# A change to a kernel

A Trainium2 kernel in raw Bass. Each change is traced through the code before it is run; then its result is given, and at the end why.

## The inputs

From the reference program:

~~~python
D_MODEL = 1024
BATCH = 1
SEQ = 256
DEPTH = 2
CHUNK = 64
PE_DIM = 256
EPS = 1e-6
M_HEADS = 4
M_DK = 256
M_DV = 256
M_QK = M_HEADS * M_DK
M_V = M_HEADS * M_DV
CONV_K = 4
R_HEADS = 4
R_DK = 256
R_DV = 512
R_QK = R_HEADS * R_DK
R_V = R_HEADS * R_DV
ROPE_BASE = 10000.0
D_FF = 4 * D_MODEL
IN_SIZES = (M_QK, M_QK, M_V, M_V, M_HEADS, M_HEADS, R_QK, R_QK, R_V, R_V, D_MODEL, D_MODEL)
N_IN = M_QK * 2 + M_V * 2 + M_HEADS * 2 + R_QK * 2 + R_V * 2 + D_MODEL * 2
F_GATE_OFFSET = M_QK * 2 + M_V * 2 + M_HEADS
GLA_HEADS = 4
GLA_VW = D_MODEL // 2
GLA_DV = GLA_VW // GLA_HEADS
GLA_KW = GLA_VW // 2
GLA_DK = GLA_KW // GLA_HEADS
GLA_LORA = 16
GLA_TAU = 16.0
GLA_CHUNK = 64
RWKV_W = D_MODEL - GLA_VW
RWKV_HEAD = 64
RWKV_HEADS = RWKV_W // RWKV_HEAD
RWKV_W_LORA = 32
RWKV_A_LORA = 32
RWKV_G_LORA = 96
RWKV_LNX_EPS = 64e-5
ATT_HEADS = 8
ATT_HEAD = D_MODEL // ATT_HEADS
IDX_HEADS = 8
IDX_DIM = 64
TOPK_MAX = 256
Q_BLOCK = 128
ROPE_THETA = 10000.0
NEG = -1e30
def setup_inputs(seed=0):
    out = dict(first_inputs(seed))
    for name, value in second_inputs(seed + 1).items():
        if name != "x":
            out[name + "_2"] = value
    return out
def setup_inputs(seed=0):
    import zlib
    import numpy as np
    out = dict(_drawn_inputs(seed))
    spreads = {}
    factors = {'conv_b': 5.812,
     'norm3_g': 3.933,
     'gla_a_b_2': 4.439,
     'gla_norm_g_2': 4.668,
     'rwkv_w2_2': 8.0,
     'rwkv_a0_2': 3.334,
     'rwkv_lnx_g_2': 2.856,
     'rwkv_lnx_b_2': 5.013}
    for name, (base, spread) in spreads.items():
        noise = np.random.default_rng([zlib.crc32(name.encode()), seed]).standard_normal(out[name].shape)
        drawn = base * np.exp(spread * noise) if base else spread * noise
        out[name] = __import__('jax').numpy.asarray(drawn.astype(out[name].dtype))
    for name, factor in factors.items():
        out[name] = (out[name] * factor).astype(out[name].dtype)
    return out
~~~

## The kernel

This version passes the check below. Parts that the changes do not touch are left out, as marked.

~~~python
from contextlib import ExitStack
import numpy as np
import concourse.bass as bass
from concourse import mybir
F32 = mybir.dt.float32
F32R = mybir.dt.float32r
U32 = mybir.dt.uint32
ALU = mybir.AluOpType
ACT = mybir.ActivationFunctionType
AXX = mybir.AxisListType.X
P = 128
D = 1024
S = 256
TT = S // P
KD = D // P
LAYERS = 2
CW = 512
KB = 4
TW = KB * CW
RAW = 4
SPLIT = 2
# ... lines 22 to 69 left out
CHUNK_T = 64
# ... lines 71 to 95 left out
KEYS, PH, PK = 128, 8, 16
JH = KEYS // 2
PAIRS = JH // 2
GT = 4
HOT = 3
# ... lines 101 to 113 left out
UNITS = 2 * KD
GROUPS_IN = {}
_g = 0
for _p in range(FIRST_GATED, LAST_GATED + 1):
    _units = (7, UNITS - 1) if _p == FIRST_GATED else (3, 9) if _p == LAST_GATED else (4, 9, UNITS - 1)
# ... lines 119 to 121 left out
PAIRS_BEFORE = {_h: _p + (_u == UNITS - 1) for _p in GROUPS_IN for _u, _h in GROUPS_IN[_p]}
# ... lines 123 to 125 left out
def mid_groups(p):
    return [g for u, g in GROUPS_IN.get(p, ()) if u < UNITS - 1]
def end_groups(p):
    return [g for u, g in GROUPS_IN.get(p, ()) if u == UNITS - 1]
# ... lines 130 to 168 left out
HALVES = tuple(slice(t * P, (t + 1) * P) for t in range(TT))
FT = EW // P
# ... lines 171 to 192 left out
class Order:
    def __init__(self, eng, own):
        self.eng, self.own, self.count = eng, own, {}
    def __call__(self, ins, signal=None):
        s = self.own if signal is None else signal
        self.count[s] = self.count.get(s, 0) + 1
        ins.then_inc(s, 1)
        self.eng.wait_ge(s, self.count[s])
    def also(self, ins):
        self.count[self.own] = self.count.get(self.own, 0) + 1
        ins.then_inc(self.own, 1)
    def done(self, signal):
# ... lines 205 to 208 left out
class Common:
    def __init__(self, nc, ctx, weights):
        def sb(name, shape, dt=F32):
            return ctx.enter_context(nc.sbuf_tensor(name, shape, dt))
        def sem(name):
            return ctx.enter_context(nc.semaphore(name))
# ... lines 215 to 217 left out
        self.w_hi = sb("w_hi", [P, SPLIT, TW], F32R)
        self.w_lo = sb("w_lo", [P, SPLIT, TW], F32R)
        self.x = sb("x", [P, TT, D])
        self.act_hi = sb("act_hi", [P, KD, S], F32R)
        self.act_lo = sb("act_lo", [P, KD, S], F32R)
        self.ident = self.lead[:, 0:P]
        self.small = self.lead[:, P:P + SMALL]
        self.const_lead = self.lead[:, P + SMALL:P + SMALL + CONSTS_B - CONST_LEAD]
        self.psum = [ctx.enter_context(nc.psum_tensor(f"bank{b}", [P, CW], F32)) for b in range(8)]
# ... lines 227 to 238 stand in the diff
        return ctx.enter_context(nc.semaphore(name))
    memory = ExitStack()
    const_a = sb("const_a", [P, CONSTS_A], F32, memory)
    def cst(name):
        first, n = CONST_A[name]
        return const_a[:, first:first + n]
    eps_sb = sb("eps_sb", [P, 1], F32, memory)
    eps = eps_sb[:, :]
# ... lines 247 to 342 left out
    with nc.Block() as block:
        @block.sync
        def _(sp):
# ... lines 346 to 348 left out
            with sp.Fori(1, LAYERS * TILES_A // RAW + 1) as n:
                for r in range(RAW):
                    sp.wait_ge(lo_ready, n * RAW + (r - RAW + 1))
# ... lines 352 to 373 left out
                        pool.dma_start(pt_sb, p_t[layer]).then_inc(pe_loaded, 16)
                    pool.dma_start(row[:, r % RROW, :], rows[layer, r].partition_broadcast(P)).then_inc(row_loaded[r % RROW], 16)
            for r in range(2):
                wait_read(pool, ROW_CHUNK[ROWS_A - RROW + r], LAYERS - 1)
            pool.dma_start(row[:, 0:2, :].rearrange("p a n -> p (a n)"), final_row.partition_broadcast(P)).then_inc(final_loaded, 16)
        def row_slot(name, i, k=0):
            r = ROW_OF[name, i] + k
            return row[:, r % RROW, :], row_loaded[r % RROW], 16 * (r // RROW + 1)
        @block.tensor
# ... lines 383 to 389 stand in the diff
                return nc.tensor.matmul(dst, ll, rh, start=False, stop=last)
            wide_ident = ident.unsqueeze(1).broadcast_to([P, CW // P, P])
            def warm(bank, n):
                for _ in range(n):
                    nc.tensor.matmul(psum[bank][:, :], ident, wide_ident, start=True, stop=True)
            def natural(base, k0, c, per, hi, lo, ready, tiles, half):
                for j in range(per) if tiles is None else tiles:
                    k = k0 + j
                    pe.wait_ge(hi_ready, base + (k + 1))
                    apart = half is not None and j == per - 1
                    for group in [(t,) for t in range(TT)] if apart else [tuple(range(TT))]:
                        for kk in range(KB):
                            ki, ws = j * KB + kk, slice(kk * CW, (kk + 1) * CW)
                            if ready is not None and 0 in group:
# ... lines 404 to 410 stand in the diff
                            for t in group:
                                last = nc.tensor.matmul(psum[2 * (c % 2) + t][:, :], hi[:, ki, t * P:(t + 1) * P], w_lo[:, k % SPLIT, ws],
                                                        start=False, stop=ki == per * KB - 1)
                        if apart and 0 in group:
                            last.then_inc(half, 1)
                    last.then_inc(tile_used, 1)
            def featured(base, k0, c, hi, lo, ready):
                for j in range(2):
                    k = k0 + j
                    pe.wait_ge(hi_ready, base + (k + 1))
                    order = [(kk, f) for f in range(4) for kk in range(KB)] if ready is None else [(kk, f) for kk in range(KB) for f in range(4)]
                    for kk, f in order:
                        if ready is not None and f == 0:
                            ready(j, kk)
# ... lines 425 to 431 stand in the diff
                        dst = psum[2 * (c % 2) + f // 2][:, (f % 2) * S:(f % 2 + 1) * S]
                        last = nc.tensor.matmul(dst, w_lo[:, k % SPLIT, ws], hi[:, ki, :], start=False, stop=ki == KD - 1 and f % 2 == 1)
                    last.then_inc(tile_used, 1)
            def transposes(src, blocks, first=0):
                for b in range(first // 2, (first + blocks) // 2):
                    for k in (2 * b, 2 * b + 1):
                        for t in range(TT):
                            last = nc.tensor.transpose(psum[4 + b][:, (k % 2) * S + t * P:(k % 2) * S + (t + 1) * P],
# ... lines 440 to 442 left out
            for layer in range(LAYERS):
# ... lines 444 to 447 left out
                def nat(name, i, hi, lo, ready=None, tiles=None, half=None, warmth=0):
                    if tiles is None or 0 in tiles:
                        bank_free(CHUNK[name, i])
                        warm(2 * (CHUNK[name, i] % 2), warmth)
                    natural(base, TILE[name, i], CHUNK[name, i], PER_CHUNK[name], hi, lo, ready, tiles, half)
                def feat(name, i, hi, lo, ready=None):
                    bank_free(CHUNK[name, i])
                    featured(base, TILE[name, i], CHUNK[name, i], hi, lo, ready)
# ... lines 456 to 469 left out
                def input_gates(j, kk):
# ... lines 471 to 474 left out
                    for t in range(TT):
                        for k in range(KD):
                            ts = slice(t * P, (t + 1) * P)
                            last = mm3(psum[6][:, t * 8:t * 8 + 8], act_hi[:, k, ts], act_lo[:, k, ts], gw_hi[:, k, :],
                                       gw_lo[:, k, :], k == 0, k == KD - 1)
                    last.then_inc(gate_mm, 1)
                feat("mqk", 0, act_hi, act_lo, input_gates)
                feat("mqk", 1, act_hi, act_lo)
# ... lines 483 to 489 left out
                feat("mqk", 2, act_hi, act_lo)
# ... lines 491 to 494 left out
                feat("mqk", 3, act_hi, act_lo)
# ... lines 496 to 504 left out
                nat("mv", 0, act_hi, act_lo)
                nat("mv", 1, act_hi, act_lo)
# ... lines 507 to 542 left out
                attend(0, MDV + 1, lambda t, h: val_m[:, t, h, :], mqk_ready, CHUNK["mv", 1], my_read,
                       lambda i, j: nat("mo", i, act_hi, act_lo, tiles=(j,)), warmth=2)
                nat("gm", 0, act_hi, act_lo)
                nat("gm", 1, act_hi, act_lo, tiles=(0,), warmth=3)
                pe.wait_ge(y_ready, 2 + layer * A_LAYER["y_ready"])
                transposes(lambda k, t: y[:, t, k * P:(k + 1) * P], KD)
                nat("gm", 1, act_hi, act_lo, tiles=(1,))
                nat("bm", 0, mix_hi, mix_lo, by_bank(T_YM), warmth=1)
                nat("bm", 1, mix_hi, mix_lo)
                for i in range(4):
                    feat("rqk", i, act_hi, act_lo)
                for i in range(4):
                    nat("rv", i, act_hi, act_lo)
                attend(HEADS, RDV, lambda t, h: val_r[:, t, h * RDV:(h + 1) * RDV], rqk_ready, CHUNK["rv", 3], ry_read,
                       lambda i, j: nat("rg", i, act_hi, act_lo, tiles=(j,)))
                nat("rg", 2, act_hi, act_lo)
                nat("rg", 3, act_hi, act_lo, warmth=3)
                nat("gr", 0, act_hi, act_lo)
                pe.wait_ge(y_ready, 6 + layer * A_LAYER["y_ready"])
                transposes(lambda k, t: y[:, t, k * P:(k + 1) * P], KD)
                nat("gr", 1, act_hi, act_lo)
# ... lines 564 to 577 left out
                for half, (one, two) in enumerate((("ffa1", "ffa2"), ("ffb1", "ffb2"))):
                    for i in range(4):
                        feat(one, i, act_hi, act_lo, by_bank(T_H2) if half == 0 and i == 0 else None)
# ... lines 581 to 587 left out
                nat("peg", 0, act_hi, act_lo, by_bank(T_H3))
# ... lines 589 to 594 left out
                last.then_inc(pe_mm, 1)
                nat("peg", 1, act_hi, act_lo, half=half_done)
                wait_read(pe, CHUNK["peg", 0], layer)
                warm(2 * (CHUNK["peg", 0] % 2), 4 if layer else 3)
            pe.wait_ge(x_ready, 1)
            for k in range(KD):
                nc.tensor.transpose(psum[4 + k // 2][:, (k % 2) * S:(k % 2) * S + P], x[:, 0, k * P:(k + 1) * P], ident)
        @block.scalar
        def _(act):
# ... lines 604 to 610 stand in the diff
                if n:
                    act.wait_ge(front_added, n)
                else:
                    act.wait_ge(eps_ready, 1)
                    act.wait_ge(x_loaded, 16)
                for t in range(TT):
                    do(nc.scalar.activation(junk[:, 0:CW], x[:, t, 0:CW], ACT.Square, accum_out=front[:, t:t + 1]))
                do(nc.scalar.activation(front_eps[:, :], front[:, :], ACT.Identity, bias=eps, scale=1.0 / D))
            def rest_squares(n, t):
# ... lines 620 to 630 left out
            for layer in range(LAYERS):
# ... lines 632 to 635 left out
                def taken(name, i):
                    act.wait_ge(tile_used, base + (TILE[name, i] + PER_CHUNK[name]))
                def norm(i):
# ... lines 639 to 647 left out
                    for b in range(KD // 2):
                        act.wait_ge(trans_done, first + b + 1 + layer * A_LAYER["trans_done"])
                        for k in (2 * b, 2 * b + 1):
                            ins = nc.scalar.activation(act_hi[:, k, :], psum[4 + b][:, (k % 2) * S:(k % 2 + 1) * S], ACT.Copy,
                                                       scale=col[:, g0 + k:g0 + k + 1])
                            do(ins, t_hi if k % 2 else None)
# ... lines 654 to 718 left out
                def gates(name, i, func, dst, src=None):
                    stream(name, i)
                    wait_read(act, CHUNK[name, i], layer)
                    do(nc.scalar.activation(dst, pre[:, :, :] if src is None else src, func), gated)
# ... lines 723 to 798 left out
                        else:
                            taken("peg", i)
                        do(nc.scalar.activation(gate[:, t, i * CW:(i + 1) * CW], psum[2 * (c % 2) + t][:, :], ACT.Sigmoid), gated)
                        if i and t == 0:
                            rest_squares(n, 0)
                root(0)
                rest_squares(n, 1)
                root(1)
        @block.vector
# ... lines 808 to 813 stand in the diff
            V.memset(eps, EPS).then_inc(eps_ready, 1)
            for layer in range(LAYERS):
                base = layer * TILES_A
                def stream(name, i, left=0):
                    for j in range(PER_CHUNK[name] - left):
                        split_lo(base, TILE[name, i] + j + SPLIT)
                def taken(name, i):
                    dve.wait_ge(tile_used, base + (TILE[name, i] + PER_CHUNK[name]))
                def row_of(name, i, k=0):
# ... lines 823 to 825 left out
                def norm(i, name=None):
                    if i:
# ... lines 828 to 833 left out
                        do.done(read_dve)
# ... lines 835 to 847 left out
                    for b in range(KD // 2):
                        dve.wait_ge(t_hi, first + b + 1 + layer * A_LAYER["t_hi"])
                        for k in (2 * b, 2 * b + 1):
                            do(V.scalar_tensor_tensor(out=act_lo[:, k, :], in0=psum[4 + b][:, (k % 2) * S:(k % 2 + 1) * S],
# ... lines 852 to 872 left out
                def convolve(i, a):
                    dve.wait_ge(tap_ready, 2 * i + a + 1 + layer * A_LAYER["tap_ready"])
                    for j in range(1, 4):
                        for f in (2 * a, 2 * a + 1):
                            w = COL["convw"] + 16 * j + 4 * i + f
                            ins = V.scalar_tensor_tensor(out=conv[:, f, :], in0=shifted[:, f, j:j + S], scalar=col[:, w:w + 1],
                                                         in1=conv[:, f, :], op0=ALU.mult, op1=ALU.add)
                            do(ins, conv_done if j == 3 and f % 2 else None)
# ... lines 881 to 910 left out
                for h in range(HEADS):
                    m = psum[4 + h // 2][:, (h % 2) * S:(h % 2 + 1) * S]
                    for b, t, masked in ((0, 0, 1), (1, 1, 0), (2, 1, 1)):
                        dst, src = decayed[:, h, b, :], m[:, t * P:(t + 1) * P]
                        ins = V.tensor_tensor(dst, src, cst("mask"), ALU.add) if masked else V.tensor_copy(dst, src)
                        do(ins, mmask_ready if b == 2 else None)
# ... lines 917 to 992 left out
                for i in range(2):
# ... lines 994 to 996 left out
                    for t in range(TT):
                        cs = slice(i * CW, (i + 1) * CW)
                        do(V.tensor_tensor(merged[:, t, cs], psum[2 * (CHUNK["bm", i] % 2) + t][:, :], gate[:, t, cs], ALU.mult), read_dve if t else None)
# ... lines 1000 to 1055 left out
                for i in range(2):
# ... lines 1057 to 1061 left out
                    for t in range(TT):
                        cs = slice(i * CW, (i + 1) * CW)
                        do(V.tensor_tensor(pre[:, t, :], psum[2 * (CHUNK["br", i] % 2) + t][:, :], gate[:, t, cs], ALU.mult), read_dve if t else None)
                        do(V.tensor_tensor(merged[:, t, cs], merged[:, t, cs], pre[:, t, :], ALU.add), merged_ready if t else None)
                split_lo(base, TILE["out", 0] + 1)
                mixed(T_MG, 0, (2, 3))
                def add(name, i, t, signal):
                    cs = slice(i * CW, (i + 1) * CW)
                    do(V.tensor_tensor(x[:, t, cs], x[:, t, cs], psum[2 * (CHUNK[name, i] % 2) + t][:, :], ALU.add), signal)
# ... lines 1071 to 1080 left out
                for half, (one, two) in enumerate((("ffa1", "ffa2"), ("ffb1", "ffb2"))):
# ... lines 1082 to 1087 left out
                    for i in range(2):
                        last = half and i
                        stream(two, i, left=3 if last else 0)
                        if half:
                            r = row_of(two, i)
                            for t in range(TT):
                                cs = slice(i * CW, (i + 1) * CW)
                                do(V.tensor_tensor(x[:, t, cs], x[:, t, cs], r, ALU.add))
# ... lines 1096 to 1103 left out
                for i in range(2):
# ... lines 1105 to 1107 left out
                    for t in range(TT):
                        dve.wait_ge(gated, 10 + TT * i + t + 1 + layer * A_LAYER["gated"])
                        cs = slice(i * CW, (i + 1) * CW)
                        do(V.tensor_tensor(pre[:, t, :], psum[4 + 2 * i + t][:, :], gate[:, t, cs], ALU.mult))
                        do(V.tensor_tensor(x[:, t, cs], x[:, t, cs], pre[:, t, :], ALU.add), half_added if i else None)
                    do.done(read_dve)
                    if i == 0:
                        dve.sem_inc(front_added, 1)
            dve.wait_ge(final_loaded, 16)
            for t in range(TT):
                dve.wait_ge(std_ready, TT * 3 * LAYERS + t + 1)
                do(V.reciprocal(rstd[:, t:t + 1], rstd[:, t:t + 1]))
                do(V.scalar_tensor_tensor(out=x[:, t, :], in0=x[:, t, :], scalar=rstd[:, t:t + 1], in1=row[:, 0:2, :].rearrange("p a n -> p (a n)"),
                                          op0=ALU.mult, op1=ALU.mult), x_ready)
    memory.close()
# ... lines 1123 to 1128 stand in the diff
        return stack.enter_context(nc.sbuf_tensor(name, shape, dt))
    def sem(name):
        return ctx.enter_context(nc.semaphore(name))
    const_rest = sb("const_rest", [P, CONST_LEAD - CONST_EVEN])
    small, const_lead = m.small, m.const_lead
    def cst(name):
        first, n = CONST_B[name]
        if first < CONST_EVEN:
            return const_even[:, first:first + n]
# ... lines 1138 to 1258 left out
    c_lo = sb("c_lo", [P, 2, 2 * S], F32R, summing)
# ... lines 1260 to 1269 left out
    before = {}
    holder = {}
    for _k in range(total):
        places = [_k - base - uv for uv in PEER_UV if 0 <= _k - base - uv < TRIPLE]
        buffer[_k] = places[0] % 3 if places else _k % SPLIT
        before[_k] = holder.get(buffer[_k])
        holder[buffer[_k]] = _k
    def hi_of(k):
        return w_hi3[:, :] if buffer[k] == SPLIT else w_hi[:, buffer[k], :]
# ... lines 1279 to 1324 left out
    def wait_lo(eng, k):
        by_pool, count = LO_COUNT[k - base] if k >= base else (False, k + 1)
        eng.wait_ge(lo_pool if by_pool else lo_ready, count)
# ... lines 1328 to 1358 left out
    def _(pool):
        pool.dma_start(side_raw[:, :, :], side_w).then_inc(side_loaded, 16)
        pool.dma_start(const_even[:, :], consts_b[:, 0:CONST_EVEN]).then_inc(b_const, 16)
        pool.dma_start(const_rest[:, :], consts_b[:, CONST_EVEN:CONST_LEAD]).then_inc(b_const, 16)
        pool.dma_start(const_lead, consts_b[:, CONST_LEAD:CONSTS_B]).then_inc(b_const, 16)
        pool.dma_start(lora[:, :], lora_w).then_inc(even_loaded, 16)
        pool.dma_start(ecol[:, :], ecols).then_inc(even_loaded, 16)
        pool.dma_start(erow[:, :], erows.partition_broadcast(P)).then_inc(even_loaded, 16)
        def ln_load(n):
            pool.dma_start(ln_rows_at[n][:, 0, :], ln_rows[2 * n].partition_broadcast(P)).then_inc(ln_loaded, 16)
# ... lines 1369 to 1374 stand in the diff
            lo(base + k)
        pool.wait_ge(tr_lo, 8)
        ln_load(0)
        pool.dma_start(keys_sb, keys[0]).then_inc(keys_loaded, 16)
        def peer_layer(layer):
            first, g0 = base + PEER_UV[layer], GROUPS * layer
            def weigh(g):
                pool.wait_ge(hot_eq, g0 + g + 1)
                at = hot_j[:, g % HOT, :, :]
                nc.gpsimd.tensor_tensor(at, at, ijg[:, 2, g * GT:(g + 1) * GT].unsqueeze(2).broadcast_to([P, GT, KEYS]), ALU.mult).then_inc(hot_ready, 1)
            for q in range(FIRST_GATED):
                if q in LO_BY_POOL:
                    lo(first + q)
            for g in range(HOT):
                weigh(g)
            for p in range(FIRST_GATED, LAST_GATED + 1):
# ... lines 1391 to 1393 left out
                if p + 2 in LO_BY_POOL:
                    lo(first + p + 2)
# ... lines 1396 to 1409 left out
    def _(pe):
        mm = nc.tensor.matmul
        def halves_of(ki, split):
            if split is not None and ki % 2 == 0:
                pe.wait_ge(tr_lo, split + ki // 2 + 1)
# ... lines 1415 to 1418 left out
        def natural(name, i, tiles=(0, 1), split=None, half=None):
# ... lines 1420 to 1422 left out
            for j in tiles:
                k = k0 + j
                pe.wait_ge(hi_ready, k + 1)
                apart = half is not None and j == 1
                for group in [(t,) for t in range(TT)] if apart else [tuple(range(TT))]:
                    for kk_ in range(KB):
                        ki, ws = j * KB + kk_, slice(kk_ * CW, (kk_ + 1) * CW)
                        if 0 in group:
                            halves_of(ki, split)
# ... lines 1432 to 1438 stand in the diff
                        for t in group:
                            last = mm(psum[2 * (c % 2) + t][:, :], act_hi[:, ki, HALVES[t]], w_lo[:, k % SPLIT, ws], start=False, stop=ki == KD - 1)
                    if apart and 0 in group:
                        last.then_inc(half, 1)
                last.then_inc(tile_used, 1)
        def featured(name, i, split=None):
            c, k0 = CHUNK_B[name, i], base + TILE_B[name, i]
            if c >= 2:
                wait_read(pe, c - 2)
            for j in range(2):
                k = k0 + j
                pe.wait_ge(hi_ready, k + 1)
                for f in range(4):
                    for kk_ in range(KB):
                        ki = j * KB + kk_
                        if f == 0:
                            halves_of(ki, split)
# ... lines 1456 to 1462 stand in the diff
                        ki = j * KB + kk_
                        ws = slice(kk_ * CW + f * P, kk_ * CW + (f + 1) * P)
                        dst = psum[2 * (c % 2) + f // 2][:, (f % 2) * S:(f % 2 + 1) * S]
                        last = mm(dst, w_lo[:, k % SPLIT, ws], act_hi[:, ki, :], start=False, stop=ki == KD - 1 and f % 2 == 1)
                last.then_inc(tile_used, 1)
        def transposes(src, ready=None, warmth=(0, 0), halves=range(TT)):
            for t in halves:
                if ready is not None:
                    for _ in range(warmth[t]):
                        mm(psum[4][:, :].rearrange("p (k s) -> p k s", k=2)[:, :, HALVES[t]], ident, wide_ident[:, 0:2, :], start=True, stop=True)
# ... lines 1473 to 1482 left out
        for g in range(2):
            for k in range(KD):
                dst, ws = psum[4][:, g * S:(g + 1) * S], slice(g * P, (g + 1) * P)
                mm(dst, side_hi[:, k, ws], act_hi[:, k, :], start=k == 0 and g == 0, stop=False)
                mm(dst, side_hi[:, k, ws], act_lo[:, k, :], start=False, stop=False)
                last = mm(dst, side_lo[:, k, ws], act_hi[:, k, :], start=False, stop=k == KD - 1 and g == 1)
# ... lines 1489 to 1507 left out
        for t in range(TT):
            last = mm(psum[6 + t][:, :], side_t[G2[0], 0, HALVES[t]], lora[G2[0], G2[1]], start=True, stop=True)
# ... lines 1510 to 1513 left out
        for e in range(2):
            for t in range(TT):
                for g in range(GP):
                    es = slice(e * GDK, (e + 1) * GDK)
                    last = mm(psum[4 + e][:, (t * GP + g) * P:(t * GP + g + 1) * P], kin[es, g, HALVES[t]], qin[es, g, HALVES[t]],
                              start=True, stop=True)
        last.then_inc(even_pe, 1)
        for t in range(TT):
            for g in range(GP):
                last = nc.tensor.transpose(psum[6][:, (t * GP + g) * P:(t * GP + g + 1) * P], en[:, g, HALVES[t]], ident)
# ... lines 1524 to 1530 left out
        for t in range(TT):
            warm(4 + t, 1)
            by_dve("bonus", t)
            for f in range(FT):
                mm(psum[7][:, t * RH + 2 * f:t * RH + 2 * f + 2], kt[:, f, HALVES[t]], rkind[:, f, :], start=True, stop=True)
            for f in range(FT):
                last = mm(psum[4 + t][:, 2 * f:2 * f + 2], sq[:, f, HALVES[t]], cst("half"), start=True, stop=True)
# ... lines 1538 to 1541 left out
        for t in range(TT):
            for c in range(CH):
                cs = slice(c * CHUNK_T, (c + 1) * CHUNK_T)
                for g in range(GP):
                    last = mm(psum[2 * t + c][:, g * S:(g + 1) * S], konat[cs, (t * GP + g) * P:(t * GP + g + 1) * P],
                              gv[cs, t, g * S:(g + 1) * S], start=True, stop=True)
# ... lines 1548 to 1555 left out
        for t in range(TT):
            for g in range(GP):
                for c in range(CH):
                    if t or c:
                        mm(psum[6 + t][:, g * S:(g + 1) * S], qz[:, c, g, HALVES[t]], state[:, t * CH + c, g, :],
# ... lines 1561 to 1567 left out
        for t in range(TT):
            by_dve("tilde", t)
            for n, src in enumerate((ar[:, :, 0, HALVES[t]], bt[:, :, HALVES[t]], kt[:, :, HALVES[t]], rkv[:, 2, :, HALVES[t]])):
# ... lines 1571 to 1585 left out
        for n in range(LEVELS):
            for t in range(TT):
# ... lines 1588 to 1590 left out
                for e, f in heads:
                    hs = slice((e * FT + f) * CHUNK_T, (e * FT + f + 1) * CHUNK_T)
                    for cs in chunks:
                        last = mm(psum[4 * t][cs, hs], lrb[cs, t, e, f, 0, :], dd[cs, t, e, f, :], start=True, stop=True)
                last.then_inc(rw_pe, 1)
            for t in range(TT):
# ... lines 1597 to 1599 left out
                for e, f in heads:
                    hs = slice((e * FT + f) * CHUNK_T, (e * FT + f + 1) * CHUNK_T)
                    for cs in chunks:
                        last = mm(psum[4 * t + 2][cs, hs], xx[cs, t, e, f, :], dt_[cs, t, e, f, :], start=True, stop=True)
                        if n < LEVELS - 1:
                            last = mm(psum[4 * t + 1][cs, hs], dt_[cs, t, e, f, :], xx[cs, t, e, f, :], start=True, stop=True)
                last.then_inc(rw_pe, 1)
        for t in range(TT):
            by_dve(f"d{LEVELS - 1}", t)
            for f in range(FT):
                for e in range(2):
                    hs, es = slice((2 * f + e) * RN, (2 * f + e + 1) * RN), slice(e * RN, (e + 1) * RN)
                    for c, cs in enumerate(chunks):
                        mm(psum[4 * t][cs, hs], lrk[cs, t, e, f, 0, :], nat["v"][cs, t, hs], start=True, stop=True)
                        last = mm(psum[4 * t + 2 + c][es, f * CHUNK_T:(f + 1) * CHUNK_T], nat["a"][cs, t, hs], dt_[cs, t, e, f, :],
# ... lines 1615 to 1617 left out
        def corrections(t):
            for f, e, hs in head_of:
                for c, cs in enumerate(chunks):
                    last = mm(psum[4 * t + 1][cs, hs], dt_[cs, t, e, f, :], zz[cs, t, hs], start=f == 0 and e == 0,
# ... lines 1622 to 1627 left out
        def direct(t):
            for f, e, hs in head_of:
                for cs in chunks:
                    mm(psum[4 * t][cs, hs], lrk[cs, t, e, f, 1, :], nat["v"][cs, t, hs], start=f == 0 and e == 0, stop=False)
# ... lines 1632 to 1637 left out
        for n in range(CHUNKS):
            t, c = n // CH, n % CH
            cs, at = chunks[c], slice(n * CHUNK_T, (n + 1) * CHUNK_T)
            grown = psum[4 * t + 2 + c]
            if n:
                pe.wait_ge(chain_dve, 2 * n)
                for f in range(FT):
                    last = mm(psum[4 * t + 1][cs, f * P:(f + 1) * P], tat[:, f, at], s_all[:, n - 1, f, :], start=False, stop=f == FT - 1)
# ... lines 1646 to 1648 left out
                for f in range(FT):
                    last = mm(psum[4 * t][cs, f * P:(f + 1) * P], ar[:, f, 1, at], s_all[:, n - 1, f, :], start=False, stop=False)
# ... lines 1651 to 1654 left out
            if n < CHUNKS - 1:
                for f in range(FT):
                    fs = slice(f * P, (f + 1) * P)
                    last = mm(grown[:, fs], nat["b"][cs, t, fs], uu[cs, t, fs], start=False, stop=f == FT - 1)
                last.then_inc(chain_pe, 1)
            for f, e, hs in head_of:
                last = mm(psum[4 * t][cs, hs], lrb[cs, t, e, f, 1, :], uu[cs, t, hs], start=False, stop=f == FT - 1 and e == 1)
# ... lines 1662 to 1671 left out
        def peer_layer(layer, split):
# ... lines 1673 to 1677 left out
            for t in range(TT):
                for h in range(PH):
                    last = mm(psum[4 * (1 - t) + h // 2][:, (h % 2) * 2 * KEYS:(h % 2 + 1) * 2 * KEYS], pq[:, h, HALVES[t]], keys_sb[:, h, :],
# ... lines 1681 to 1695 left out
            def hidden(p):
                k = tile + hidden_at(p)
                pe.wait_ge(hi_ready, k + 1)
                if p - 2 in WEIGHED:
                    pe.wait_ge(weighed, w0 + WEIGHED.index(p - 2) + 1)
                elif p > 1:
                    pe.wait_ge(gelu_ready, p0 + p - 1)
                wh, wl = hi_of(k), lo_of(k)
                after = dict(GROUPS_IN.get(p, ()))
                done = 0
                def product(of, jj, by, **marks):
                    nonlocal done
# ... lines 1708 to 1713 stand in the diff
                        gates(after[done // 3 - 1])
                for jj in range(2):
                    for kk_ in range(KD):
                        product(wh, jj, act_hi, start=kk_ == 0 and jj == 0, stop=False)
                        product(wh, jj, act_lo, start=False, stop=False)
                wait_lo(pe, k)
                for jj in range(2):
                    for kk_ in range(KD):
                        product(wl, jj, act_hi, start=False, stop=kk_ == KD - 1 and jj == 1)
            def output(o):
                k = tile + output_at(o)
                begin, end = o == 0, o == EXPERT_PAIRS - 1
                pe.wait_ge(hi_ready, k + 1)
                pe.wait_ge(c_lo_ready, p0 + o + 1)
                wh, wl = hi_of(k), lo_of(k)
                for group in [(t,) for t in range(TT)] if end else [tuple(range(TT))]:
                    parts = [(t, jj, c) for t in group for jj in range(2) for c in range(2)]
# ... lines 1731 to 1737 stand in the diff
                        last = mm(psum[2 * t + c][:, :], c_hi[:, o % 2, cs], wl[:, ws], start=False, stop=end and jj == 1)
                    if end and 0 in group:
                        last.then_inc(half_done, 1)
                last.then_inc(tile_used, 1)
            for p in range(HELD):
                hidden(p)
                if p == SELECTED:
                    for t in range(TT):
# ... lines 1746 to 1773 left out
        for t in range(TT):
# ... lines 1775 to 1778 left out
            for h in range(IH // 2):
                last = mm(psum[4 + h][:, 0:2 * n].rearrange("p (c s) -> p c s", c=2), qi_t[:, h, HALVES[t]],
# ... lines 1781 to 1787 left out
        def logits(t, hh):
            for h in range(4 * hh, 4 * hh + 4):
                dst = psum[h // 2][:, (h % 2) * S:(h % 2 + 1) * S] if t else psum[4 + hh][:, (h % 4) * P:(h % 4 + 1) * P]
                last = mm(dst, q_t[:, h, HALVES[t]], k_t[:, 0:(t + 1) * P], start=True, stop=True)
            last.then_inc(odd_pe, 1)
        def turn_weights(t, hh):
            pe.wait_ge(odd_dve, ODD_DVE[f"N{t}{hh}"])
            for h in range(4 * hh, 4 * hh + 4):
                for s in range(t + 1):
                    dst = psum[h // 2][:, ((h % 2) * TT + s) * P:((h % 2) * TT + s + 1) * P] if t else psum[6 + hh][:, (h % 4) * P:(h % 4 + 1) * P]
                    last = nc.tensor.transpose(dst, logit_at[t][:, h, HALVES[s]], ident)
# ... lines 1799 to 1831 left out
        natural("oout", 0, (0,))
        pe.wait_ge(att_lo, 2 * TT)
        natural("oout", 0, (1,))
        natural("oout", 1, half=half_done)
        peer_layer(1, 16)
    @block.scalar
    def _(act):
        do = Order(act, act_own)
        def split_hi(k):
# ... lines 1841 to 1847 stand in the diff
                split_hi(base + TILE_B[name, i] + j + SPLIT)
        def taken(name, i):
            act.wait_ge(tile_used, base + TILE_B[name, i] + 2)
        def bank(name, i, t):
            return psum[2 * (CHUNK_B[name, i] % 2) + t]
        def split_t(first):
            for b in range(KD // 2):
                act.wait_ge(tr_done, first + b + 1)
                do(A.activation(act_hi[:, 2 * b:2 * b + 2, :].rearrange("p k s -> p (k s)"), psum[4 + b][:, :], ACT.Copy), tr_hi)
# ... lines 1857 to 1910 left out
        for n, name in enumerate("rkv"):
# ... lines 1912 to 1921 left out
            if n == 1:
                act.wait_ge(even_dve, EVEN_DVE["decayed"])
                for t in range(TT):
                    by_dve("cumsum", t)
                    ts = HALVES[t]
                    do(A.activation(pinc[:, :, ts], cw[:, :, ts], ACT.Exp))
                    do(A.activation(pinv[:, :, ts], cw[:, :, ts], ACT.Exp, scale=-1.0))
                    do(A.activation(pm[:, :, ts], pm[:, :, ts], ACT.Exp), rw_act)
# ... lines 1930 to 1960 left out
        def peer_layer(layer, t0):
# ... lines 1962 to 1977 left out
            def gelu(p):
                act.wait_ge(tile_used, tile + hidden_at(p) + 1)
# ... lines 1980 to 1986 left out
            def stage(g):
                act.wait_ge(applied, g0 + g + 1)
                src = psum[GATE_BANKS[g % len(GATE_BANKS)]][:, :].rearrange("p (j t) -> p j t", t=GT)
                j0, ts = 2 * PAIRS_BEFORE[g], slice(g * GT, (g + 1) * GT)
                A.activation(hid[:, j0:HELD_J, ts], src[:, j0:HELD_J, :], ACT.Copy)
# ... lines 1992 to 1995 left out
            def upper(o):
# ... lines 1997 to 1999 left out
                if o > 1:
                    act.wait_ge(tile_used, tile + output_at(o - 2) + 1)
# ... lines 2002 to 2009 left out
            for q in range(2 * EXPERT_PAIRS):
# ... lines 2011 to 2030 left out
                if q == SELECTED:
                    for t in range(TT):
                        act.wait_ge(sel_t, 2 * layer + t + 1)
                        do(A.activation(ijg[:, :, HALVES[t]], psum[6 + t][:, 0:3 * P].rearrange("p (n s) -> p n s", n=3), ACT.Copy), ijg_ready)
# ... lines 2035 to 2074 left out
        for t, hh in UNITS_BY_HEADS:
            act.wait_ge(odd_pe, ODD_PE[f"O{t}{hh}"])
            do(A.activation(act_hi[:, 4 * hh:4 * hh + 4, HALVES[t]], psum[4 + 2 * t + hh][:, :].rearrange("p (h s) -> p h s", h=4), ACT.Copy), att_hi)
        stream("oout", 0)
        stream("oout", 1, (0,))
        layer_norm(2)
        peer_layer(1, 16)
        layer_norm(3)
    @block.vector
    def _(dve):
        do = Order(dve, dve_own)
        def bcast(ap, shape):
            return ap.broadcast_to(shape)
# ... lines 2088 to 2093 stand in the diff
                split_lo(base + TILE_B[name, i] + j + SPLIT)
        def taken(name, i):
            dve.wait_ge(tile_used, base + TILE_B[name, i] + 2)
        def bank(name, i, t):
            return psum[2 * (CHUNK_B[name, i] % 2) + t]
        def split_t(first):
            for b in range(KD // 2):
                dve.wait_ge(tr_hi, first + b + 1)
                ks = slice(2 * b, 2 * b + 2)
                do(V.tensor_tensor(act_lo[:, ks, :].rearrange("p k s -> p (k s)"), psum[4 + b][:, :],
# ... lines 2104 to 2108 left out
        def layer_norm(n, done, inputs):
            dve.wait_ge(ln_loaded, 32 * (n + 1))
            for t in range(TT):
                if t == 0:
                    dve.wait_ge(half_done, n + 1)
                else:
                    dve.wait_ge(tile_used, done)
# ... lines 2116 to 2164 left out
        for t in range(TT):
            ts = HALVES[t]
            do(V.tensor_scalar(sgw[:, :, ts], sgw[:, :, ts], -float(np.exp(-0.5)), None, ALU.mult))
            for f in range(FT):
                do.also(V.tensor_tensor_scan(cw[:, f, ts], cst("keep")[:, 0:P], sgw[:, f, ts], 0.0, ALU.mult, ALU.add))
            do.settle()
            do(V.tensor_tensor(pm[:, :, ts], cw[:, :, ts], sgw[:, :, ts], ALU.subtract), rw_dve)
# ... lines 2172 to 2183 left out
        for n, name in enumerate("rkv"):
# ... lines 2185 to 2193 left out
            if n == 1:
                for t in range(TT):
                    ts = HALVES[t]
                    for f in range(FT):
                        do.also(V.tensor_scalar(kk[:, f, ts], k[:, f, ts], ecolumn("k_k", f), None, ALU.mult))
                        do.also(V.tensor_scalar(kp[:, f, ts], asig[:, f, ts], -1.0, ecolumn("k_a", f), ALU.add, ALU.mult))
                    do.settle()
                    do.also(V.tensor_tensor(sq[:, :, ts], kk[:, :, ts], kk[:, :, ts], ALU.mult))
                    do(V.scalar_tensor_tensor(out=kp[:, :, ts], in0=kp[:, :, ts], scalar=1.0, in1=k[:, :, ts], op0=ALU.add, op1=ALU.mult))
                    do(V.tensor_tensor(kt[:, :, ts], r[:, :, ts], kp[:, :, ts], ALU.mult), rw_dve)
# ... lines 2204 to 2233 left out
        for t in range(TT):
            ts = HALVES[t]
            by_act("decays", t)
            do.also(V.tensor_tensor(ar[:, :, 1, ts], r[:, :, ts], pinc[:, :, ts], ALU.mult))
            by_pe("norm", t)
            do(V.tensor_tensor(kk[:, :, ts], kk[:, :, ts], psum[4 + t][:, :].rearrange("p (f s) -> p f s", f=FT), ALU.mult))
            do.also(V.scalar_tensor_tensor(out=ar[:, :, 0, ts], in0=kk[:, :, ts], scalar=-1.0, in1=pm[:, :, ts], op0=ALU.mult, op1=ALU.mult))
            do(V.tensor_tensor(bt[:, :, ts], kk[:, :, ts], asig[:, :, ts], ALU.mult))
            do.also(V.tensor_tensor(bt[:, :, ts], bt[:, :, ts], pinv[:, :, ts], ALU.mult))
            do.settle()
            do(V.tensor_tensor(kt[:, :, ts], kp[:, :, ts], pinv[:, :, ts], ALU.mult), rw_dve)
# ... lines 2245 to 2253 left out
        for t in range(TT):
            by_pe("lr", t)
            for n, dst in enumerate((lrb, lrk)):
                for e in range(2):
                    ins = V.tensor_tensor(dst[:, t, e, :, :, :].rearrange("p f a s -> p f (a s)"), psum[4 * t + 2 * n + e][:, :].rearrange("p (f s) -> p f s", f=FT),
                                          bcast(cst("strict_upto").unsqueeze(1), [P, FT, P]), ALU.mult)
                    do.also(ins) if n == 0 or e == 0 else do(ins, rw_dve)
# ... lines 2261 to 2292 left out
        def statistics(t):
# ... lines 2294 to 2297 left out
            for h in range(RH):
                ins = V.bn_aggr(rstat[:, t, h, :], r6[:, h, :])
                do.also(ins) if h < RH - 1 else do(ins, rw_dve)
# ... lines 2301 to 2313 left out
        for n in range(CHUNKS):
            t, c = n // CH, n % CH
            cs = slice(c * CHUNK_T, (c + 1) * CHUNK_T)
            dve.wait_ge(chain_pe, 2 * n + 1)
            do(V.tensor_copy(uu[cs, t, :], psum[4 * t + 1][cs, :]), chain_dve)
# ... lines 2319 to 2341 left out
        def peer_layer(layer, t0):
# ... lines 2343 to 2390 left out
            def one_hot(g):
# ... lines 2392 to 2394 left out
                for keys_at, dst in ((1, hot_j), (0, hot_i)):
                    ins = V.tensor_tensor(dst[:, g % HOT, :, :], bcast(psum[0][:, 0:KEYS].unsqueeze(1), [P, GT, KEYS]),
                                          bcast(ijg[:, keys_at, tok].unsqueeze(2), [P, GT, KEYS]), ALU.is_equal)
                ins.then_inc(hot_eq, 1)
# ... lines 2399 to 2417 left out
            def lower(o):
# ... lines 2419 to 2426 left out
                V.tensor_tensor(halves(c_lo[:, o % 2, :]), src, halves(c_hi[:, o % 2, :]).bitcast(F32), ALU.subtract).then_inc(c_lo_ready, 1)
# ... lines 2428 to 2463 left out
        def rope(dst, src, width, t, signal=None):
# ... lines 2465 to 2485 left out
        def index_score(t):
            n = (t + 1) * P
            dve.wait_ge(odd_act, ODD_ACT[f"index{t}"])
            for h in range(IH):
                wh = wi[:, t, h:h + 1]
                if h == 0:
                    do(V.tensor_scalar(score[:, t, 0:n], rel[:, t, h, 0:n], wh, None, ALU.mult))
                else:
                    do(V.scalar_tensor_tensor(out=score[:, t, 0:n], in0=rel[:, t, h, 0:n], scalar=wh, in1=score[:, t, 0:n], op0=ALU.mult, op1=ALU.add))
# ... lines 2495 to 2570 left out
        for n, (t, hh) in enumerate(UNITS_BY_HEADS):
            hs = slice(4 * hh, 4 * hh + 4)
            dve.wait_ge(att_hi, n + 1)
            do(V.tensor_tensor(act_lo[:, hs, HALVES[t]], psum[4 + 2 * t + hh][:, :].rearrange("p (h s) -> p h s", h=4),
                               act_hi[:, hs, HALVES[t]].bitcast(F32), ALU.subtract), att_lo)
# ... lines 2576 to 2615 left out
def _first_block_arrays(i):
    w = []
    rows, cols, bgate = [], [], []
    for l in range(LAYERS):
# ... lines 2620 to 2629 left out
        ws = {"bm": i["w_bm"][l], "br": i["w_br"][l], "out": i["w_out"][l], "ffa1": ff1[:, :2048], "ffa2": ff2[:2048],
              "ffb1": ff1[:, 2048:], "ffb2": ff2[2048:], "peg": i["w_pe_gate"][l]}
        for name, _, _ in ORDER_A:
            w.append(_weight_tiles(ws[name] if name in ws else part(name)))
# ... lines 2634 to 2731 left out
~~~

## The check

Each version is built for the chip and then run in the instruction-level simulator with its race detector on. The run must end, and the outputs must be finite and agree with the reference within bounds. A version can fail by a data race, a semaphore race, a deadlock, NaN or inf, wrong values, a read of memory that it has not written, or a refusal by the build. The simulator fills memory that was never written with NaN and refuses most reads of bytes that still belong to an earlier tile. The race detector takes semaphore waits and drains, with what follows from them, as order. Queue order serves between TensorE's matmuls and transposes, except in the row-tile case below; on another engine it does not order a compute instruction's write after an earlier compute instruction's read, whatever the distance. It also counts as data races, when nothing orders them, two engines on one PSUM bank and 32-partition quadrant, reads included; two matmuls from different row tiles of one tiling mode into one bank and quadrant; and two Pool instructions in which different Q7 cores both read or both write the same 16 partitions, the cores being counted from each operand's start partition. A wait on an engine's compute instruction covers its earlier compute instructions. Most reads of SBUF or PSUM bytes last written under another tensor's name are refused, padding included.

## Change 1, to the kernel above

~~~diff
--- before.py
+++ after.py
@@ -227,12 +227,14 @@
         self.raw_loaded = [sem(f"raw_loaded{r}") for r in range(RAW)]
         self.hi_ready = sem("hi_ready")
         self.lo_ready = sem("lo_ready")
+        self.hi_used = sem("hi_used")
         self.tile_used = sem("tile_used")
         self.x_ready = sem("x_ready")
         self.out_stored = sem("out_stored")
 def first_block(nc, ctx, m, x_in, rows, cols, bgate, p_t, w_pe, final_row, identity, consts_a):
     raw, w_hi, w_lo, x, act_hi, act_lo, ident, psum = m.raw, m.w_hi, m.w_lo, m.x, m.act_hi, m.act_lo, m.ident, m.psum
     raw_loaded, hi_ready, lo_ready, tile_used, x_ready = m.raw_loaded, m.hi_ready, m.lo_ready, m.tile_used, m.x_ready
+    hi_used = m.hi_used
     def sb(name, shape, dt=F32, stack=ctx):
         return stack.enter_context(nc.sbuf_tensor(name, shape, dt))
     def sem(name):
@@ -383,7 +385,7 @@
         def _(pe):
             def mm2(dst, lh, ll, rh, first):
                 nc.tensor.matmul(dst, lh, rh, start=first, stop=False)
-                nc.tensor.matmul(dst, ll, rh, start=False, stop=False)
+                return nc.tensor.matmul(dst, ll, rh, start=False, stop=False)
             def mm3(dst, lh, ll, rh, rl, first, last):
                 nc.tensor.matmul(dst, lh, rh, start=first, stop=False)
                 nc.tensor.matmul(dst, lh, rl, start=False, stop=False)
@@ -404,7 +406,9 @@
                                 ready(j, kk)
                             for t in group:
                                 ts = slice(t * P, (t + 1) * P)
-                                mm2(psum[2 * (c % 2) + t][:, :], hi[:, ki, ts], lo[:, ki, ts], w_hi[:, k % SPLIT, ws], ki == 0)
+                                by_hi = mm2(psum[2 * (c % 2) + t][:, :], hi[:, ki, ts], lo[:, ki, ts], w_hi[:, k % SPLIT, ws], ki == 0)
+                        if TT - 1 in group:
+                            by_hi.then_inc(hi_used, 1)
                         pe.wait_ge(lo_ready, base + (k + 1))
                         for kk in range(KB):
                             ki, ws = j * KB + kk, slice(kk * CW, (kk + 1) * CW)
@@ -425,7 +429,8 @@
                         ki, ws = j * KB + kk, slice(kk * CW + f * P, kk * CW + (f + 1) * P)
                         dst = psum[2 * (c % 2) + f // 2][:, (f % 2) * S:(f % 2 + 1) * S]
                         nc.tensor.matmul(dst, w_hi[:, k % SPLIT, ws], hi[:, ki, :], start=ki == 0 and f % 2 == 0, stop=False)
-                        nc.tensor.matmul(dst, w_hi[:, k % SPLIT, ws], lo[:, ki, :], start=False, stop=False)
+                        by_hi = nc.tensor.matmul(dst, w_hi[:, k % SPLIT, ws], lo[:, ki, :], start=False, stop=False)
+                    by_hi.then_inc(hi_used, 1)
                     pe.wait_ge(lo_ready, base + (k + 1))
                     for kk, f in order:
                         ki, ws = j * KB + kk, slice(kk * CW + f * P, kk * CW + (f + 1) * P)
@@ -604,7 +609,7 @@
             def split_hi(base, k, free=True):
                 act.wait_ge(raw_loaded[k % RAW], base * (16 // RAW) + 16 * (k // RAW + 1))
                 if free:
-                    act.wait_ge(tile_used, base + (k - 1))
+                    act.wait_ge(hi_used, base + (k - 1))
                 nc.scalar.activation(w_hi[:, k % SPLIT, :], raw[:, k % RAW, :], ACT.Copy).then_inc(hi_ready, 1)
             do = Order(act, act_step)
             def front_squares(n):
@@ -808,6 +813,8 @@
         def _(dve):
             def split_lo(base, k):
                 dve.wait_ge(hi_ready, base + (k + 1))
+                if base + k >= SPLIT:
+                    dve.wait_ge(tile_used, base + (k - 1))
                 nc.vector.tensor_tensor(w_lo[:, k % SPLIT, :], raw[:, k % RAW, :], w_hi[:, k % SPLIT, :].bitcast(F32), ALU.subtract).then_inc(lo_ready, 1)
             V = nc.vector
             do = Order(dve, dve_step)
@@ -1123,6 +1130,7 @@
 def second_block(nc, ctx, m, base, erows, ecols, lora_w, side_w, keys, ln_rows, consts_b, spill, out):
     raw, w_hi, w_lo, x, act_hi, act_lo, ident, psum = m.raw, m.w_hi, m.w_lo, m.x, m.act_hi, m.act_lo, m.ident, m.psum
     raw_loaded, hi_ready, lo_ready, tile_used = m.raw_loaded, m.hi_ready, m.lo_ready, m.tile_used
+    hi_used = m.hi_used
     V, A = nc.vector, nc.scalar
     total = base + TILES_B
     def sb(name, shape, dt=F32, stack=ctx):
@@ -1369,6 +1377,8 @@
             pool.dma_start(ln_rows_at[n][:, 1, :], ln_rows[2 * n + 1].partition_broadcast(P)).then_inc(ln_loaded, 16)
         def lo(k):
             pool.wait_ge(hi_ready, k + 1)
+            if before[k] is not None:
+                pool.wait_ge(tile_used, before[k] + 1)
             nc.gpsimd.tensor_tensor(lo_of(k), raw[:, k % RAW, :], hi_of(k).bitcast(F32), ALU.subtract).then_inc(lo_pool, 1)
         pool.wait_ge(rw_pe, TT * RW_PE["z"])
         for k in MIX_LO_BY_POOL:
@@ -1432,7 +1442,9 @@
                         for t in group:
                             dst = psum[2 * (c % 2) + t][:, :]
                             mm(dst, act_hi[:, ki, HALVES[t]], w_hi[:, k % SPLIT, ws], start=ki == 0, stop=False)
-                            mm(dst, act_lo[:, ki, HALVES[t]], w_hi[:, k % SPLIT, ws], start=False, stop=False)
+                            by_hi = mm(dst, act_lo[:, ki, HALVES[t]], w_hi[:, k % SPLIT, ws], start=False, stop=False)
+                    if TT - 1 in group:
+                        by_hi.then_inc(hi_used, 1)
                     wait_lo(pe, k)
                     for kk_ in range(KB):
                         ki, ws = j * KB + kk_, slice(kk_ * CW, (kk_ + 1) * CW)
@@ -1456,7 +1468,8 @@
                         ws = slice(kk_ * CW + f * P, kk_ * CW + (f + 1) * P)
                         dst = psum[2 * (c % 2) + f // 2][:, (f % 2) * S:(f % 2 + 1) * S]
                         mm(dst, w_hi[:, k % SPLIT, ws], act_hi[:, ki, :], start=ki == 0 and f % 2 == 0, stop=False)
-                        mm(dst, w_hi[:, k % SPLIT, ws], act_lo[:, ki, :], start=False, stop=False)
+                        by_hi = mm(dst, w_hi[:, k % SPLIT, ws], act_lo[:, ki, :], start=False, stop=False)
+                by_hi.then_inc(hi_used, 1)
                 wait_lo(pe, k)
                 for f in range(4):
                     for kk_ in range(KB):
@@ -1708,6 +1721,8 @@
                     ws = slice((2 * kk_ + jj) * P, (2 * kk_ + jj + 1) * P)
                     ins = mm(psum[4 + p % 2][:, jj * S:(jj + 1) * S], of[:, ws], by[:, kk_, :], **marks)
                     done += 1
+                    if done == 2 * UNITS:
+                        ins.then_inc(hi_used, 1)
                     if done == 3 * UNITS:
                         ins.then_inc(tile_used, 1)
                     if done % 3 == 0 and done // 3 - 1 in after:
@@ -1731,7 +1746,9 @@
                     for t, jj, c in parts:
                         cs, ws = slice(jj * S + t * P, jj * S + (t + 1) * P), slice(jj * D + c * CW, jj * D + (c + 1) * CW)
                         mm(psum[2 * t + c][:, :], c_hi[:, o % 2, cs], wh[:, ws], start=begin and jj == 0, stop=False)
-                        mm(psum[2 * t + c][:, :], c_lo[:, o % 2, cs], wh[:, ws], start=False, stop=False)
+                        by_hi = mm(psum[2 * t + c][:, :], c_lo[:, o % 2, cs], wh[:, ws], start=False, stop=False)
+                    if TT - 1 in group:
+                        by_hi.then_inc(hi_used, 1)
                     wait_lo(pe, k)
                     for t, jj, c in parts:
                         cs, ws = slice(jj * S + t * P, jj * S + (t + 1) * P), slice(jj * D + c * CW, jj * D + (c + 1) * CW)
@@ -1841,7 +1858,7 @@
             if k < total:
                 act.wait_ge(raw_loaded[k % RAW], 16 * (k // RAW + 1))
                 if before[k] is not None:
-                    act.wait_ge(tile_used, before[k] + 1)
+                    act.wait_ge(hi_used, before[k] + 1)
                 A.activation(hi_of(k), raw[:, k % RAW, :], ACT.Copy).then_inc(hi_ready, 1)
         def stream(name, i, tiles=(0, 1)):
             for j in tiles:
@@ -2088,6 +2105,8 @@
         def split_lo(k):
             if k < total and not LO_COUNT[k - base][0]:
                 dve.wait_ge(hi_ready, k + 1)
+                if before[k] is not None:
+                    dve.wait_ge(tile_used, before[k] + 1)
                 V.tensor_tensor(lo_of(k), raw[:, k % RAW, :], hi_of(k).bitcast(F32), ALU.subtract).then_inc(lo_ready, 1)
         def stream(name, i, tiles=(0, 1)):
             for j in tiles:
~~~

### Trace

1. Hunks in order.
 - Common and `first_block`: new semaphore `hi_used`, unpacked.
 - First block PE: `mm2` returns its second matmul. `natural` and `featured` increment `hi_used` after the w_hi products of a tile.
 - First block ACT: `split_hi` waits `hi_used` instead of `tile_used`, same number `base + (k - 1)`.
 - First block DVE: `split_lo` gains a `tile_used` wait before writing `w_lo[:, k % SPLIT, :]`.
 - `second_block`: unpacks `hi_used`. Pool `lo` gains a `tile_used` wait.
 - Second block PE: `natural`, `featured`, `hidden` and `output` increment `hi_used`.
 - Second block ACT: `split_hi` waits `hi_used` at `before[k] + 1`. DVE `split_lo` gains a `tile_used` wait.
 No shape, bank or tile address changes.

2. Is `hi_used` incremented exactly once per tile?
 - First block `natural`: with `apart` false, the one group is (0, 1), so `TT - 1 in group` holds once. With `apart` true the groups are (0,) and (1,), and only the second increments, after both halves have read w_hi.
 - `featured`: one increment per j, after all 16 (kk, f) pairs.
 - `hidden`: UNITS = 2 * KD = 16. The hi loops issue 2 * 8 * 2 = 32 products, and `done == 2 * UNITS` is 32, the last of them. `tile_used` follows at 48.
 - `output`: with `end` there are two groups and only the one holding t = 1 increments.
 The count rises by one per tile, in step with `tile_used`, so the totals match.

3. Can the `hi_used` count be met by different engines? Every increment is on a TensorE matmul. The Trainium skill's TensorE page says matmuls start and complete in program order, so value n means the hi products of tiles 0 to n-1 are complete. No semaphore race comes from it.

4. Is w_lo still guarded? Tile k writes slot k % 2, last read by the lo products of tile k-2.
 - k = 0, 1: `base + k >= SPLIT` is false at layer 0 and nothing has been there before.
 - k = 2: DVE waits `tile_used >= 1`, so tile 0 is finished.
 - First tile of layer 1: base + 0 - 1 asks for every tile but the last of layer 0, and that last tile uses the other slot if TILES_A is even. The loop bound `LAYERS * TILES_A // RAW + 1` and slot arithmetic rest on a multiple of RAW, so the parity holds.
 - Second block: `before[k] + 1` names the holder of the same buffer, for DVE and Pool alike.
 This side is closed by the added waits.

5. Could the added waits deadlock? DVE needs `tile_used >= k-1` before lo of tile k. PE reaches that after lo of tile k-2, issued earlier. Formerly `hi_ready >= k+1` already implied the same `tile_used` value, so no stronger condition is placed on DVE or Pool. ACT's new wait is weaker than its old one. No cycle appears.

6. Who reads w_hi? TensorE does, and also the subtraction: `nc.vector.tensor_tensor(w_lo[...], raw[...], w_hi[:, k % SPLIT, :].bitcast(F32), ALU.subtract)`, on Pool in its `lo`. Is the overwrite of w_hi still ordered after that second reader?
 - Before: ACT waited `tile_used >= k-1`. PE increments it after `pe.wait_ge(lo_ready, ...)` for tile k-2, so the count carried the subtraction of tile k-2 along.
 - After: `by_hi.then_inc(hi_used, 1)` stands before `pe.wait_ge(lo_ready, base + (k + 1))`. Where `apart` is false, for tile k-2 the increment needs only its hi products, which needed `hi_ready`, and PE's earlier `lo_ready` waits reach lo of tile k-3 at most.
 So there `hi_used >= k-1` alone need say nothing of the subtraction of tile k-2.

7. Does another wait in `split_hi` cover it? `raw_loaded[k % RAW]`: SP loads raw slot r in trip n after `lo_ready >= n * RAW + (r - RAW + 1)`. For tile k = 4n + r that is k - 3, meaning lo of tile k-4. Trial k = 4: raw needs `lo_ready >= 1`, hi needs `hi_used >= 3`. Tile 2's lo is `lo_ready = 3`, which neither requires. The slot is 4 % 2 = 0, the one tile 2's subtraction reads.

8. Could ACT's other work close it? In the first block `gates` runs `wait_read` after `stream`. If that waits for DVE's read of the chunk, it would follow DVE's own stream for that chunk and cover the next two tiles. Such places may be ordered by that side path; the lines of `wait_read` are left out.

9. A printed stretch without any such wait: ACT in the second block has
 `stream("oout", 0)`
 `stream("oout", 1, (0,))`.
 With k0 the first oout tile these issue `split_hi(k0+2)`, `split_hi(k0+3)`, `split_hi(k0+4)` back to back. The third overwrites an earlier tile's w_hi buffer. If its holder is k0+2, the wait is `hi_used >= k0+3`. PE gives that in `natural("oout", 1, ...)`, tile 0, before `wait_lo(pe, k0+2)`. The raw wait reaches only lo of k0.

10. Could PE have met a DVE signal issued after that subtraction? Before oout tile 1, PE waits `att_lo, 2 * TT`, from the loop over UNITS_BY_HEADS on DVE. lo of k0+2 needs `hi_ready` of k0+2, and ACT issues that split after its `att_hi` loop, on which the DVE loop itself waits. The last `att_lo` depends on the last `att_hi`, and putting the subtraction ahead of that loop would make DVE wait on `hi_ready` for a split that ACT issues only later, in program order after `att_hi`; DVE's lines 2576 on are where the stream would naturally stand, and they are left out. If it stands there, no `att_lo` covers it.

11. The hidden tiles of `peer_layer` repeat the pattern: `hi_used` at product 32 precedes `wait_lo`, and Pool may do the subtraction for tiles in `LO_BY_POOL`, between weighing work. ACT then rewrites the buffer on a count that need not include Pool. A `gelu_ready` wait on PE comes from ACT's own side and carries no Pool order.

12. Weighing: counts, w_lo guards and progress hold. The riskiest access is ACT's write of w_hi against the DVE or Pool subtraction that still reads the same bytes two tiles back. The detector goes by waits, so an unordered pair counts even where timing is kind. Values would probably survive in timing. The forecast is a data race in w_hi.

Verdict before the run: it fails with a data race (chance of passing: 9 in 100).

### Result

The version failed with a data race.

~~~text
RaceCondition: Single-core race (core 0)
WRITE(w_hi) without proper synchronization with prior op READ(w_hi) which is DVE instruction #18, but this WRITE is only synchronized with DVE instructions through #17.
Prior Instruction I-9393 : DVE TensorTensor wait:S[hi_ready]>=2 out=[dt.float32r@w_lo_set+2048:[[4096, 128], [1, 2048]]] in=[dt.float32@raw_set+2048:[[8192, 128], [1, 2048]], dt.float32@w_hi_set+2048:[[4096, 128], [1, 2048]]] op=AluOpType.subtract  update:S[lo_ready]++1
Current Instruction I-7773 : ACT Activation wait:S[hi_used]>=2 out=[dt.float32r@w_hi_set+2048:[[4096, 128], [1, 2048]]] in=[dt.float32@raw_set+6144:[[8192, 128], [1, 2048]], 0, 1, 0] func=ActivationFunctionType.Copy  update:S[hi_ready]++1
~~~

## Trying a fix

Step 6 found it: ACT I-7773 writes tile 3's w_hi after `hi_used` >= 2, unordered with DVE #18, tile 1's subtraction. Each `split_hi` needs the previous holder's lo count, and a trailing `tile_used` wait keeps the order later ACT reads took from `stream`.

~~~diff
--- before.py
+++ after.py
@@ -611,5 +611,8 @@
                 if free:
                     act.wait_ge(hi_used, base + (k - 1))
+                    act.wait_ge(lo_ready, base + (k - 1))
                 nc.scalar.activation(w_hi[:, k % SPLIT, :], raw[:, k % RAW, :], ACT.Copy).then_inc(hi_ready, 1)
+                if free:
+                    act.wait_ge(tile_used, base + (k - 1))
             do = Order(act, act_step)
             def front_squares(n):
@@ -1860,5 +1863,8 @@
                 if before[k] is not None:
                     act.wait_ge(hi_used, before[k] + 1)
+                    wait_lo(act, before[k])
                 A.activation(hi_of(k), raw[:, k % RAW, :], ACT.Copy).then_inc(hi_ready, 1)
+                if before[k] is not None:
+                    act.wait_ge(tile_used, before[k] + 1)
         def stream(name, i, tiles=(0, 1)):
             for j in tiles:
~~~

The lo count orders each w_hi write after the subtraction, with `wait_lo` choosing Pool's or DVE's semaphore. The wait after the split restores the finished-chunk guarantee for PSUM reads that follow `stream`. Every added condition was implied by the old `tile_used` wait, so a deadlock is unlikely. What remains is a left-out consumer of weight tiles, or a left-out wait that took its order through `hi_ready`. Chance of passing: 88 in 100.

The patched version passed the check.

The run confirms the cure: the lo waits before each copy order it after the subtraction. The patched version was not run on a chip. The trailing `tile_used` waits, which no run tested alone, order more than the message asks. They hold ACT's later work. In the first block they do not hold its next split, whose `hi_used` count already implies them. That later reads need them is a guess, as the first block's ACT `stream` is left out.

## Why change 1 failed

The deciding rule, that an overwrite must be ordered after every earlier read of the bytes, comes from the message; the Trainium skill's overview calls engines independent and unsynchronised concurrent access a real hazard. Before the change, the `tile_used` increment stood after PE's wait for the low part, and so carried the subtraction to ACT.

A late DVE on a chip could subtract tile 3's high part from tile 1's raw data, so the harm is not just the checker's; whether timing hides it was not run.

The trace in hindsight. The forecast of a data race in `w_hi` was right, and step 6 decided it. Step 7's trial at k = 4 recounts correctly; the message shows the same fault one tile earlier.

Step 8 left `wait_read` open; the result shows that no side path covers tile 3. Steps 10 and 11 rest on left-out lines, about where DVE streams and which tiles Pool takes. Step 11 is wrong that a `gelu_ready` wait carries no Pool order: ACT's `gelu(p)` first waits `tile_used` for that hidden tile, and PE increments it after `wait_lo(pe, k)`. That order covers the subtraction of the earlier hidden tile, not of the tile whose `hi_used` PE is about to increment. Whether ACT's own `tile_used` waits in `gelu` and `upper` come before the split in question rests on left-out lines. The message shows no race in the second block; any there would be closed by `wait_lo` in the patched version. Step 12's "Values would probably survive in timing" is a guess that the run does not test.

To carry over. When a buffer's release moves to an earlier signal of one reader, list every other engine that reads the buffer, and check whether the old signal carried that reader's completion through a wait the new signal now precedes.
